# Moving the middle of the dt / cumulative-decay computation from the Vector engine to GpSimd, and reordering the first SSM group's convolution work around it

A Trainium2 kernel in raw Bass, reviewed for correctness before it was run.

## The reference

~~~python
import math
import jax, jax.numpy as jnp
from jax import lax
import numpy as np
D_MODEL = 1024
BATCH = 1
SEQ = 512
DEPTH = 2
DEC_BATCH = 8
DEC_SEQ = 4
PAST_LEN = 2048
PAGE_SIZE = 128
N_META = 16
N_ATTN = (DEPTH + 1) // 2
N_SSM = DEPTH // 2
WINDOW = 128
BLOCK = WINDOW
HEAD_DIM = 128
ATTN_WIDTH = 2 * D_MODEL
N_HEADS = ATTN_WIDTH // HEAD_DIM
N_KV_HEADS = 4
GQA_GROUP = N_HEADS // N_KV_HEADS
ATTN_PROJ = ATTN_WIDTH + 2 * N_KV_HEADS * HEAD_DIM + ATTN_WIDTH
D_INNER = 2 * D_MODEL
SSM_HEAD_DIM = 64
SSM_HEADS = D_INNER // SSM_HEAD_DIM
D_STATE = 128
SSM_GROUPS = 4
CONV_W = 4
CONV_DIM = D_INNER + 2 * SSM_GROUPS * D_STATE
SSM_PROJ = D_INNER + CONV_DIM + SSM_HEADS
SSM_CHUNK = 128
EPS = 1e-6
kernel_name = "swa_sink_mamba2_interleaved_step"
def rmsnorm(x, w):
    xf = x.astype(jnp.float32)
    y = xf * lax.rsqrt(jnp.mean(xf * xf, axis=-1, keepdims=True) + EPS)
    return (y * w.astype(jnp.float32)).astype(x.dtype)
def attn_project(u, w_in, q_norm_w, k_norm_w):
    b, L, _ = u.shape
    proj = u @ w_in
    q, k, v, g = jnp.split(proj, [ATTN_WIDTH, ATTN_WIDTH + N_KV_HEADS * HEAD_DIM,
                                  ATTN_WIDTH + 2 * N_KV_HEADS * HEAD_DIM], axis=-1)
    q = rmsnorm(q.reshape(b, L, N_KV_HEADS, GQA_GROUP, HEAD_DIM), q_norm_w)
    k = rmsnorm(k.reshape(b, L, N_KV_HEADS, HEAD_DIM), k_norm_w)
    v = v.reshape(b, L, N_KV_HEADS, HEAD_DIM)
    return q, k, v, g
def attend_with_sink(q, k, v, mask, sinks):
    s = jnp.einsum('...qkgd,...skd->...kgqs', q, k).astype(jnp.float32) * (HEAD_DIM ** -0.5)
    s = jnp.where(mask, s, -jnp.inf)
    sink = sinks.reshape(N_KV_HEADS, GQA_GROUP)[..., None, None].astype(jnp.float32)
    m = jnp.maximum(jnp.max(s, axis=-1, keepdims=True), sink)
    p = jnp.exp(s - m)
    p = p / (jnp.sum(p, axis=-1, keepdims=True) + jnp.exp(sink - m))
    return jnp.einsum('...kgqs,...skd->...qkgd', p.astype(v.dtype), v)
def swa_prompt(u, w_in, q_norm_w, k_norm_w, sinks, w_out):
    b, L, _ = u.shape
    q, k, v, g = attn_project(u, w_in, q_norm_w, k_norm_w)
    pad = (-L) % BLOCK
    Lp = L + pad
    nb = Lp // BLOCK
    qb = jnp.pad(q, ((0, 0), (pad, 0), (0, 0), (0, 0), (0, 0))).reshape(b, nb, BLOCK, N_KV_HEADS, GQA_GROUP, HEAD_DIM)
    kb = jnp.pad(k, ((0, 0), (pad, 0), (0, 0), (0, 0))).reshape(b, nb, BLOCK, N_KV_HEADS, HEAD_DIM)
    vb = jnp.pad(v, ((0, 0), (pad, 0), (0, 0), (0, 0))).reshape(b, nb, BLOCK, N_KV_HEADS, HEAD_DIM)
    shift = ((0, 0), (1, 0), (0, 0), (0, 0), (0, 0))
    keys = jnp.concatenate([jnp.pad(kb[:, :-1], shift), kb], axis=2)
    vals = jnp.concatenate([jnp.pad(vb[:, :-1], shift), vb], axis=2)
    pos = jnp.arange(Lp).reshape(nb, BLOCK) - pad
    kpos = jnp.concatenate([pos - BLOCK, pos], axis=1)
    diff = pos[:, :, None] - kpos[:, None, :]
    mask = (diff >= 0) & (diff < WINDOW) & (kpos[:, None, :] >= 0)
    o = attend_with_sink(qb, keys, vals, mask[None, :, None, None], sinks)
    o = o.reshape(b, Lp, ATTN_WIDTH)[:, pad:]
    out = (o * jax.nn.silu(g)) @ w_out
    return out, k[:, -WINDOW:], v[:, -WINDOW:]
def swa_sample(u, ck, cv, w_in, q_norm_w, k_norm_w, sinks, w_out):
    b, S, _ = u.shape
    q, k, v, g = attn_project(u, w_in, q_norm_w, k_norm_w)
    wbuf = ck.shape[1]
    keys = jnp.concatenate([ck.astype(k.dtype), k], axis=1)
    vals = jnp.concatenate([cv.astype(v.dtype), v], axis=1)
    qpos = jnp.arange(S)
    kpos = jnp.arange(wbuf + S) - wbuf
    diff = qpos[:, None] - kpos[None, :]
    mask = (diff >= 0) & (diff < WINDOW)
    o = attend_with_sink(q, keys, vals, mask[None, None, None], sinks)
    o = o.reshape(b, S, ATTN_WIDTH)
    out = (o * jax.nn.silu(g)) @ w_out
    return out, keys[:, -wbuf:], vals[:, -wbuf:]
def ssd_chunked(x, dt, A, B, C, init_state, chunk):
    f32 = jnp.float32
    b, L, h, p = x.shape
    g, n = B.shape[2], B.shape[3]
    e = h // g
    c = L // chunk
    xg = x.reshape(b, c, chunk, g, e, p).astype(f32)
    dtg = dt.reshape(b, c, chunk, g, e).astype(f32)
    Bg = B.reshape(b, c, chunk, g, n).astype(f32)
    Cg = C.reshape(b, c, chunk, g, n).astype(f32)
    a_cum = jnp.cumsum(dtg * A.reshape(g, e).astype(f32), axis=2)
    xdt = xg * dtg[..., None]
    seg = a_cum[:, :, :, None] - a_cum[:, :, None, :]
    causal = jnp.tril(jnp.ones((chunk, chunk), dtype=bool))[:, :, None, None]
    decay = jnp.exp(jnp.where(causal, seg, -jnp.inf))
    cb = jnp.einsum('bcign,bcjgn->bcijg', Cg, Bg)
    y_diag = jnp.einsum('bcijg,bcijge,bcjgep->bcigep', cb, decay, xdt)
    decay_to_end = jnp.exp(a_cum[:, :, -1:] - a_cum)
    chunk_states = jnp.einsum('bcjgn,bcjge,bcjgep->bcgepn', Bg, decay_to_end, xdt)
    chunk_decay = jnp.exp(a_cum[:, :, -1])
    def step(s, inp):
        st, dec = inp
        return s * dec[..., None, None] + st, s
    init = init_state.reshape(b, g, e, p, n).astype(f32)
    final, starts = lax.scan(step, init, (jnp.moveaxis(chunk_states, 1, 0), jnp.moveaxis(chunk_decay, 1, 0)))
    starts = jnp.moveaxis(starts, 0, 1)
    y_off = jnp.einsum('bcign,bcgepn,bcige->bcigep', Cg, starts, jnp.exp(a_cum))
    y = (y_diag + y_off).reshape(b, L, h, p)
    return y, final.reshape(b, h, p, n)
def mamba2_mixer(u, conv_state, ssm_state, w_in, conv_w, conv_b, dt_bias, a_log, d_skip, norm_w, w_out):
    b, L, _ = u.shape
    proj = u @ w_in
    z, xbc, dt = jnp.split(proj, [D_INNER, D_INNER + CONV_DIM], axis=-1)
    xbc_full = jnp.concatenate([conv_state.astype(xbc.dtype), xbc], axis=1)
    conv = lax.conv_general_dilated(xbc_full, conv_w[:, None, :].astype(xbc.dtype), (1,), 'VALID',
                                    dimension_numbers=('NWC', 'WIO', 'NWC'),
                                    feature_group_count=CONV_DIM)
    xbc_act = jax.nn.silu(conv + conv_b)
    new_conv = xbc_full[:, -(CONV_W - 1):]
    xs, Bm, Cm = jnp.split(xbc_act, [D_INNER, D_INNER + SSM_GROUPS * D_STATE], axis=-1)
    xh = xs.reshape(b, L, SSM_HEADS, SSM_HEAD_DIM)
    Bm = Bm.reshape(b, L, SSM_GROUPS, D_STATE)
    Cm = Cm.reshape(b, L, SSM_GROUPS, D_STATE)
    dtf = jax.nn.softplus(dt.astype(jnp.float32) + dt_bias.astype(jnp.float32))
    A = -jnp.exp(a_log.astype(jnp.float32))
    chunk = min(SSM_CHUNK, L)
    pad = (-L) % chunk
    pad4 = ((0, 0), (pad, 0), (0, 0), (0, 0))
    y, final = ssd_chunked(jnp.pad(xh, pad4), jnp.pad(dtf, ((0, 0), (pad, 0), (0, 0))), A,
                           jnp.pad(Bm, pad4), jnp.pad(Cm, pad4), ssm_state, chunk)
    y = y[:, pad:] + d_skip.astype(jnp.float32)[:, None] * xh.astype(jnp.float32)
    y = y.reshape(b, L, D_INNER) * jax.nn.silu(z.astype(jnp.float32))
    yg = y.reshape(b, L, SSM_GROUPS, D_INNER // SSM_GROUPS)
    yg = yg * lax.rsqrt(jnp.mean(yg * yg, axis=-1, keepdims=True) + EPS)
    y = (yg.reshape(b, L, D_INNER) * norm_w.astype(jnp.float32)).astype(u.dtype)
    return y @ w_out, new_conv, final.astype(u.dtype)
def setup_inputs(seed: int = 0) -> dict:
    key = jax.random.key(seed)
    ks = jax.random.split(key, 24)
    f32 = jnp.float32
    w_buf = min(WINDOW, PAST_LEN)
    nrm = lambda k, shape, s=1.0: jax.random.normal(k, shape, f32) * s
    dt0 = jnp.exp(jax.random.uniform(ks[15], (N_SSM, SSM_HEADS), f32) * (math.log(0.1) - math.log(0.001)) + math.log(0.001))
    return {
        "x_prompt": nrm(ks[0], (BATCH, SEQ, D_MODEL)),
        "x_sample": nrm(ks[1], (DEC_BATCH, DEC_SEQ, D_MODEL)),
        "cache_k": nrm(ks[2], (N_ATTN, DEC_BATCH, w_buf, N_KV_HEADS, HEAD_DIM)),
        "cache_v": nrm(ks[3], (N_ATTN, DEC_BATCH, w_buf, N_KV_HEADS, HEAD_DIM)),
        "state_conv": nrm(ks[4], (N_SSM, DEC_BATCH, CONV_W - 1, CONV_DIM)),
        "state_ssm": nrm(ks[5], (N_SSM, DEC_BATCH, SSM_HEADS, SSM_HEAD_DIM, D_STATE), 0.1),
        "meta_tokens": nrm(ks[6], (N_META, D_MODEL)),
        "norm_w": 1.0 + nrm(ks[7], (DEPTH, D_MODEL), 0.02),
        "w_attn_in": nrm(ks[8], (N_ATTN, D_MODEL, ATTN_PROJ), D_MODEL ** -0.5),
        "q_norm_w": 1.0 + nrm(ks[9], (N_ATTN, HEAD_DIM), 0.02),
        "k_norm_w": 1.0 + nrm(ks[10], (N_ATTN, HEAD_DIM), 0.02),
        "attn_sinks": nrm(ks[11], (N_ATTN, N_HEADS), 0.5),
        "w_attn_out": nrm(ks[12], (N_ATTN, ATTN_WIDTH, D_MODEL), ATTN_WIDTH ** -0.5),
        "w_ssm_in": nrm(ks[13], (N_SSM, D_MODEL, SSM_PROJ), D_MODEL ** -0.5),
        "conv_w": nrm(ks[14], (N_SSM, CONV_W, CONV_DIM), CONV_W ** -0.5),
        "conv_b": nrm(ks[16], (N_SSM, CONV_DIM), 0.01),
        "dt_bias": dt0 + jnp.log(-jnp.expm1(-dt0)),
        "a_log": jnp.log(jax.random.uniform(ks[17], (N_SSM, SSM_HEADS), f32, 1.0, 16.0)),
        "d_skip": 1.0 + nrm(ks[18], (N_SSM, SSM_HEADS), 0.02),
        "ssm_norm_w": 1.0 + nrm(ks[19], (N_SSM, D_INNER), 0.02),
        "w_ssm_out": nrm(ks[20], (N_SSM, D_INNER, D_MODEL), D_INNER ** -0.5),
    }
def reference(x_prompt, x_sample, cache_k, cache_v, state_conv, state_ssm, meta_tokens, norm_w,
              w_attn_in, q_norm_w, k_norm_w, attn_sinks, w_attn_out, w_ssm_in, conv_w, conv_b,
              dt_bias, a_log, d_skip, ssm_norm_w, w_ssm_out):
    bp = x_prompt.shape[0]
    meta = jnp.broadcast_to(meta_tokens[None].astype(x_prompt.dtype), (bp, N_META, D_MODEL))
    xp = jnp.concatenate([meta, x_prompt], axis=1)
    xs = x_sample
    kp_l, vp_l, ks_l, vs_l = [], [], [], []
    cp_l, sp_l, cs_l, ss_l = [], [], [], []
    for i in range(DEPTH):
        j = i // 2
        hp = rmsnorm(xp, norm_w[i])
        hs = rmsnorm(xs, norm_w[i])
        if i % 2 == 0:
            op, kp, vp = swa_prompt(hp, w_attn_in[j], q_norm_w[j], k_norm_w[j], attn_sinks[j], w_attn_out[j])
            os_, ks_, vs_ = swa_sample(hs, cache_k[j], cache_v[j], w_attn_in[j], q_norm_w[j], k_norm_w[j],
                                       attn_sinks[j], w_attn_out[j])
            kp_l.append(kp); vp_l.append(vp); ks_l.append(ks_); vs_l.append(vs_)
        else:
            zc = jnp.zeros((bp, CONV_W - 1, CONV_DIM), xp.dtype)
            zs = jnp.zeros((bp, SSM_HEADS, SSM_HEAD_DIM, D_STATE), jnp.float32)
            op, cp, sp = mamba2_mixer(hp, zc, zs, w_ssm_in[j], conv_w[j], conv_b[j], dt_bias[j], a_log[j],
                                      d_skip[j], ssm_norm_w[j], w_ssm_out[j])
            os_, cs, ss = mamba2_mixer(hs, state_conv[j], state_ssm[j], w_ssm_in[j], conv_w[j], conv_b[j],
                                       dt_bias[j], a_log[j], d_skip[j], ssm_norm_w[j], w_ssm_out[j])
            cp_l.append(cp); sp_l.append(sp); cs_l.append(cs); ss_l.append(ss)
        xp = xp + op
        xs = xs + os_
    y_prompt = xp[:, N_META:]
    y_sample = xs
    return (y_prompt, y_sample,
            jnp.stack(kp_l), jnp.stack(vp_l), jnp.stack(cp_l), jnp.stack(sp_l),
            jnp.stack(ks_l), jnp.stack(vs_l), jnp.stack(cs_l), jnp.stack(ss_l))
_drawn_inputs = setup_inputs
def setup_inputs(seed=0):
    import zlib
    import numpy as np
    out = dict(_drawn_inputs(seed))
    spreads = {}
    factors = {'q_norm_w': 8.0,
     'attn_sinks': 64.0,
     'conv_b': 3.328,
     'd_skip': 15.302,
     'ssm_norm_w': 12.419}
    for name, (base, spread) in spreads.items():
        noise = np.random.default_rng([zlib.crc32(name.encode()), seed]).standard_normal(out[name].shape)
        drawn = base * np.exp(spread * noise) if base else spread * noise
        out[name] = __import__('jax').numpy.asarray(drawn.astype(out[name].dtype))
    for name, factor in factors.items():
        out[name] = (out[name] * factor).astype(out[name].dtype)
    return out
~~~

## The kernel before

This version passed the check below.

Parts that the change does not touch are left out, as marked.

~~~python
from contextlib import ExitStack
import numpy as np
import concourse.bass as bass
from concourse import mybir
F32 = mybir.dt.float32
F32R = mybir.dt.float32r
ACT = mybir.ActivationFunctionType
ALU = mybir.AluOpType
P = 128
D_MODEL, SEQ, N_META, DEC_B, DEC_S = 1024, 512, 16, 8, 4
PROMPT = N_META + SEQ
SAMPLE = DEC_B * DEC_S
T = PROMPT + SAMPLE
HALF = T // 2
GROUPS = 4
HEADS = 4
WIDTH = HEADS * P
SSM_H = 8
KM = D_MODEL // P
XBC = 2048 + 2 * WIDTH
EPS = 1e-6
COL = [0, 16, 144, 272, 400, 528]
LEN = [16, 128, 128, 128, 128, 32]
ORDER = [5, 0, 1, 2, 3, 4]
UNITS = len(ORDER)
STAGES = 2 * GROUPS
HALO = 3
SEG = HALO + DEC_S
CONV_IN = HALO + PROMPT + DEC_B * SEG
CONV_OUT = CONV_IN - HALO
W_SLAB = 2048
RAW_SLOTS, HI_SLOTS, LO_SLOTS = 2, 3, 2
LO_PIECE = 512
SEG_SLOTS = 3
EARLY = COL[4]
X_AT = 512 - COL[4]
X_PARTS = 4
ROW_AT = {0: (4, 32), 1: (0, 0), 2: (1, 0), 3: (2, 0), 4: (3, 0), 5: (4, 0)}
SQUARED = [1, 2, 3, 4, 0]
WARM = 20
LOW_FROM = 5
STACK = 3 * SAMPLE
TAPS_AT = 1024 - CONV_IN
BAND = P // HEADS
BANDS = P // BAND
BAND_KEYS = P + BAND
SLOTS = N_META + T
C_ID, C_MASK, C_CAUS, C_SMASK, C_LAST, C_BTOK, C_BEND, C_SUM4, C_RESET, C_SATT = np.cumsum(
    [0, 128, BAND_KEYS, 128, 32, 32, 8, 8, SAMPLE, T]).tolist()
PAIRS, PAIR = DEC_B // 2, 2 * DEC_S
OWN_AT = 2 * P
DEC_COLS = OWN_AT + SAMPLE
C_END = C_SATT + DEC_COLS
CST_COLS = C_SATT + 8 * P
NEG = -1e30
def shape_constants():
    c = np.zeros((P, C_END), np.float32)
    i, j = np.arange(P)[:, None], np.arange(P)[None, :]
    c[:, C_ID:C_ID + P] = i == j
    k, r = np.arange(BAND_KEYS)[None, :], i % BAND
    c[:, C_MASK:C_MASK + BAND_KEYS] = np.where((k > r) & (k <= r + P), 0, NEG)
    c[:, C_CAUS:C_CAUS + P] = i <= j
    a, b = np.arange(32)[:, None], np.arange(32)[None, :]
    c[:32, C_SMASK:C_SMASK + 32] = (a <= b) & (a // DEC_S == b // DEC_S)
    c[:32, C_LAST:C_LAST + 32] = a == (b // DEC_S) * DEC_S + DEC_S - 1
    s = np.arange(DEC_B)[None, :]
    c[:STACK, C_BTOK:C_BTOK + 8] = np.tile(a // DEC_S == s, (3, 1))
    c[:32, C_BEND:C_BEND + 8] = a == s * DEC_S + DEC_S - 1
# ... lines 69 to 72 left out
    c[:, C_RESET:C_RESET + T] = reset
    row = np.arange(P)[:, None]
    step, one = row % DEC_S, row // DEC_S % 2
    token = row // SAMPLE * PAIR + row % PAIR
    n = np.arange(2 * P)[None, :]
    c[:, C_SATT:C_SATT + OWN_AT] = np.where((n // P == one) & (n % P > step), 0, NEG)
    m = np.arange(SAMPLE)[None, :]
    c[:, C_SATT + OWN_AT:C_END] = np.where((token // DEC_S == m // DEC_S) & (m % DEC_S <= step), 0, NEG)
    return c
# ... lines 82 to 131 left out
def build(nc, x_prompt, x_sample, cache_k, cache_v, state_conv, state_ssm, meta_tokens, norm_w,
# ... lines 133 to 176 left out
    with ctx:
        top = [nc.sbuf_base + -nc.sbuf_base % 32]
        def at(name, shape, dt=F32, offset=None):
            size = int(np.prod(shape[1:])) * 4
            size += -size % 32
            if offset is None:
                offset, top[0] = top[0], top[0] + size
            assert offset + size <= nc.sbuf_usable_end, (name, offset + size)
# ... lines 185 to 203 left out
        alog = at("alog", [32, 1])
        aneg = at("aneg", [32, 1])
        aexp = at("aexp", [32, 1])
        base = top[0]
# ... lines 208 to 280 left out
        conv_new = at("conv_new", [27, 768], offset=where["seg1"])
        t1, t2, t3, t4 = (at(f"dt_t{i}", [32, T], offset=where["y"] + 4 * T * i) for i in range(4))
        dtT = at("dtT", [32, T], offset=where["z"])
        aT = at("aT", [32, T], offset=where["z"] + 4 * T)
        ea_in = at("ea_in", [SAMPLE, 2, 16, SAMPLE], offset=where["z"] + 8 * T)
        xsum = at("xsum", [P, T], offset=where["vT"])
# ... lines 287 to 289 left out
        pp = ctx.enter_context(nc.psum_tensor("pp", [P, 2, 512], F32))
        pS = ctx.enter_context(nc.psum_tensor("pS", [P, 2, 512], F32))
        pT_ = ctx.enter_context(nc.psum_tensor("pT_", [P, 2, 512], F32))
        pO = ctx.enter_context(nc.psum_tensor("pO", [P, 2, 512], F32))
# ... lines 294 to 297 left out
        def sem(name):
            return ctx.enter_context(nc.semaphore(name))
# ... lines 300 to 302 left out
        s_x = [sem(f"x_in{i}") for i in range(X_PARTS)]
        s_xs = sem("xs_in")
        tsq_ready = sem("tsq_ready")
        w_raw = [sem(f"w_raw{i}") for i in range(RAW_SLOTS)]
        w_hi, w_lo = sem("w_hi"), sem("w_lo")
        p_done, p_evac = sem("p_done"), sem("p_evac")
        par_tr, par_ready, ones_ready = sem("par_tr"), sem("par_ready"), sem("ones_ready")
        x_tr, x_ready, h_ready = sem("x_tr"), sem("x_ready"), sem("h_ready")
        high_x = sem("high_x")
        sqx_ready, ssx_done, rs_ready = sem("sqx_ready"), sem("ssx_done"), sem("rs_ready")
        ksq_ready, kss_done, rk_ready, k_ready = sem("ksq_ready"), sem("kss_done"), sem("rk_ready"), sem("k_ready")
        kc_in, vc_in, kct_tr, kct_ready = sem("kc_in"), sem("vc_in"), sem("kct_tr"), sem("kct_ready")
        tok_tr, tok_ready, kv_out, cache_out = sem("tok_tr"), sem("tok_ready"), sem("kv_out"), sem("cache_out")
        sq_ready, ssq_done, c_ready = sem("sq_ready"), sem("ssq_done"), sem("c_ready")
        s_done, soft_a, exp_done, p_ready = sem("s_done"), sem("soft_a"), sem("exp_done"), sem("p_ready")
        t_done, pt_ready, pv_done, o_ready = sem("t_done"), sem("pt_ready"), sem("pv_done"), sem("o_ready")
        silu_ready, og_ready, og_hi, og_lo = sem("silu_ready"), sem("og_ready"), sem("og_hi"), sem("og_lo")
        dve_step, act_step = sem("dve_step"), sem("act_step")
        neg_a, qs_ready, qs_squared = sem("neg_a"), sem("qs_ready"), sem("qs_squared")
        sm_zero, sums_picked = sem("sm_zero"), sem("sums_picked")
        o_rows_ready, o_turned = sem("o_rows_ready"), sem("o_turned")
        dt_e, dt_u, dt_ln, a_ready, a_out = (sem(n) for n in ("dt_e", "dt_u", "dt_ln", "a_ready", "a_out"))
        dt_tr, dt_tok, last_done, last_ready, dec_ready = (sem(n) for n in ("dt_tr", "dt_tok", "last_done", "last_ready", "dec_ready"))
        decin_ready = sem("decin_ready")
        ci_in, hal_tr, conv_done, act_ready = sem("ci_in"), sem("hal_tr"), sem("conv_done"), sem("act_ready")
        cn_tr, cn_new, cn_out = sem("cn_tr"), sem("cn_new"), sem("cn_out")
        e_in = [sem(f"e_in{i}") for i in range(SEG_SLOTS)]
        ec_in = [sem(f"ec_in{i}") for i in range(2)]
        ec_ready, yoff_read = sem("ec_ready"), sem("yoff_read")
        clamped, decayed = sem("clamped"), sem("decayed")
        b_ready, bmask_ready = sem("b_ready"), sem("bmask_ready")
        skip_ready = sem("skip_ready")
        sx_ready = sem("sx_ready")
        l_done, m_done = sem("l_done"), sem("m_done")
        a_done, xw_done, b_done = sem("a_done"), sem("xw_done"), sem("b_done")
        st_done, d_done = sem("st_done"), sem("d_done")
        sn_in = [sem(f"sn_in{i}") for i in range(DEC_B)]
        sn_out = [sem(f"sn_out{i}") for i in range(DEC_B)]
        c_zero, c_own_ready, yo_copied = sem("c_zero"), sem("c_own_ready"), sem("yo_copied")
        str_done, sT_ready, outer_done, sn_done, yo_done = (
            sem(n) for n in ("str_done", "sT_ready", "outer_done", "sn_done", "yo_done"))
        yz_ready, sqy_ready, ssy_done, rg_ready, yn_ready = (
            sem(n) for n in ("yz_ready", "sqy_ready", "ssy_done", "rg_ready", "yn_ready"))
        fs_tr, fs_ready, fs_out = sem("fs_tr"), sem("fs_ready"), sem("fs_out")
        yt_done, yout_ready = sem("yt_done"), sem("yout_ready")
        x_scaled = sem("x_scaled")
        y_out = [sem(f"y_out{i}") for i in range(2)]
        ident = cst[:, C_ID:C_ID + P]
        conv_wc = lambda tap, tile: par[:, tap * 24 + tile:tap * 24 + tile + 1]
# ... lines 352 to 423 left out
        def _(sp):
# ... lines 425 to 493 left out
            for g in range(GROUPS):
# ... lines 495 to 512 left out
                if g == 0:
                    load_slabs(slab_no[("x", s, 1)] + 1)
                    sp.wait_ge(a_ready, 1)
                    sp.dma_start(a_scratch, aT[:, :]).then_inc(a_out, 16)
                load_slabs(slab_no[("z", s, 1)] + 1)
                sp.wait_ge(conv_done, 6 * (g + 1))
                for b in (6, 7):
                    load_state(b)
# ... lines 521 to 554 left out
        def _(pool):
            pool.memset(ones[:, :], 1.0).then_inc(ones_ready, 1)
            pool.memset(eps[:, 0:1], EPS).then_inc(ones_ready, 1)
            pool.memset(eps[:, 1:2], EPS * P).then_inc(ones_ready, 1)
            pool.memset(c_own[:, :], 0.0).then_inc(c_zero, 1)
            for i in range(2):
                pool.memset(sm[i][:, :], 0.0).then_inc(sm_zero, 1)
            done = [0]
            beside_soft = {slab_no[("kv", s + 1, 0)] if s + 1 < GROUPS else slab_no[("out", s, 0)]: s
                           for s in range(GROUPS)}
            def split_lo(upto):
                while done[0] < upto:
                    n = done[0]
                    m = slab_elems[slabs[n][0]]
                    pool.wait_ge(w_hi, n + 1)
                    if n >= LO_SLOTS and n < len(slabs) - RAW_SLOTS:
                        pool.wait_ge(p_done, slab_done(n - LO_SLOTS))
                    for c in range(0, m, LO_PIECE):
                        piece = slice(c, c + LO_PIECE)
                        if n in beside_soft and c in (0, m // 2):
                            pool.wait_ge(soft_a, UNITS * beside_soft[n] + (5 if c else 4))
                        ins = pool.tensor_tensor(low_buf(n)[:, piece], raw[n % RAW_SLOTS][:, piece],
                                                 high_buf(n)[:, piece].bitcast(F32), ALU.subtract)
                    ins.then_inc(w_lo, 1)
                    done[0] += 1
            def decay_state(g, u):
                if u >= 2:
                    pool.wait_ge(b_done, UNITS * g + u + 1)
                    pool.wait_ge(st_done, 5 * g + u - 1)
                    k = ORDER[u] - 1
                    st = state[:, :].rearrange("p (e d) -> p e d", e=SSM_H)
                    by = ealast[:, k, SSM_H * g:SSM_H * (g + 1)].unsqueeze(2).to_broadcast([P, SSM_H, 64])
                    pool.tensor_tensor(st, st, by, ALU.mult).then_inc(decayed, 1)
            for i, (rounded, ready) in enumerate(((first_hi, first_lo), (w_hi, w_lo))):
                cols = slice(i * P, (i + 1) * P)
                lo, src, hi = (slab_view(b[0], "kv") for b in (w_lo_buf, raw, w_hi_buf))
                pool.wait_ge(rounded, 1)
                if i:
                    pool.wait_ge(h_ready, KM)
                for k in range(0, KM, 4):
                    ins = pool.tensor_tensor(lo[:, k:k + 4, cols], src[:, k:k + 4, cols],
                                             hi[:, k:k + 4, cols].bitcast(F32), ALU.subtract)
                ins.then_inc(ready, 1)
            done[0] = 1
            split_lo(slab_no[("out", GROUPS - 1, 1)] + 1)
            for k in range(1, KM - 2):
                pool.wait_ge(sqx_ready, k + 1)
                if k > 1:
                    pool.wait_ge(sx_ready, k - 1)
                first = sqx[0] if k == 1 else xsum
                pool.tensor_tensor(xsum[:, :], first[:, :], sqx[k % 2][:, :], ALU.add).then_inc(sx_ready, 1)
                if k == 3:
                    split_lo(slab_no[("dt", GROUPS, 0)] + 1)
            for g in range(GROUPS):
                s = GROUPS + g
                split_lo(slab_no[("z", s, 1)] + (1 if g else 0))
                for u in range(UNITS):
                    if g == 0 and u == 1:
                        pool.wait_ge(conv_done, 6)
                        split_lo(slab_no[("z", s, 1)] + 1)
                    if g + 1 == GROUPS and u == 3:
                        split_lo(slab_no[("z", s, 1)] + 3)
                    if g + 1 < GROUPS and u == 2:
                        split_lo(slab_no[("z", s, 1)] + 2)
                    decay_state(g, u - 1)
                decay_state(g, UNITS - 1)
                if g + 1 < GROUPS:
                    split_lo(slab_no[("z", s, 1)] + 3)
            assert done[0] == len(slabs), (done[0], len(slabs))
        @block.scalar
        def _(act):
            done = [0]
            steps = [0]
            def link(ins):
                steps[0] += 1
                ins.then_inc(act_step, 1)
                act.wait_ge(act_step, steps[0])
            def split_hi(count=1):
                for _ in range(count):
                    n = done[0]
                    m = slab_elems[slabs[n][0]]
                    act.wait_ge(w_raw[n % RAW_SLOTS], raw_target[n])
                    if n + 1 == len(slabs):
# ... lines 638 to 842 left out
            link(act.activation(aexp[:, :], alog[:, :], ACT.Exp))
            act.activation(aneg[:, :], aexp[:, :], ACT.Copy, scale=-1.0).then_inc(neg_a, 1)
            split_hi()
            for k in range(4):
# ... lines 847 to 852 left out
            act.wait_ge(p_evac, tile_done("dt", GROUPS, 0))
            link(act.activation(t2[:, :], t1[:, :], ACT.Abs, bias=dtb[:, :]))
            link(act.activation(t1[:, :], t1[:, :], ACT.Relu, bias=dtb[:, :]))
            act.activation(t2[:, :], t2[:, :], ACT.Exp, scale=-1.0).then_inc(dt_e, 1)
            act.wait_ge(dt_u, 1)
            link(act.activation(t4[:, :], t3[:, :], ACT.Ln))
            act.activation(aT[:, :], t4[:, :], ACT.Exp, scale=-1.0).then_inc(dt_ln, 1)
            split_hi()
            def silu_conv(g, i):
                k = 6 * g + i
                if i == 2 and g:
                    act.wait_ge(ssy_done, 2 * g)
                act.wait_ge(conv_done, k + 1)
                dst = bc[:, i, :] if i < 2 else xc[:, i - 2, :]
                b = conv_bc(conv_tile(g, i))
# ... lines 868 to 1039 left out
        def _(pe):
# ... lines 1041 to 1093 left out
            def sum_tokens():
                pe.wait_ge(tsq_ready, len(SQUARED))
                for c in range(6):
                    rows = slice(ROW_AT[c][1], ROW_AT[c][1] + LEN[c])
                    col = c % 5
                    mm = pe.matmul(fO[:, X_AT + COL[c]:X_AT + COL[c] + LEN[c]],
                                   ssum[rows, col:col + 1].to_broadcast([LEN[c], P]), ident[rows, rows],
                                   start=True, stop=True)
                mm.then_inc(ssx_done, 1)
# ... lines 1103 to 1150 left out
            def sum_q(s):
# ... lines 1152 to 1157 left out
                for half, (t0, t1) in enumerate(((0, 9 * BAND), (9 * BAND, 17 * BAND))):
                    for h in range(HEADS):
                        mm = pe.matmul(pT_[BAND * h:BAND * (h + 1), half, 0:t1 - t0], ones[:, 0:BAND],
                                       sq[h][:, t0:t1], start=True, stop=True)
                mm.then_inc(ssq_done, 1)
            def scores(s, u):
# ... lines 1164 to 1301 left out
            def part_a(g, u):
# ... lines 1303 to 1309 left out
                if v:
                    pe.wait_ge(xw_done, v)
                if u == 1:
                    pe.wait_ge(sn_done, DEC_B * (g + 1))
# ... lines 1314 to 1318 left out
            def start_states(g, fill):
# ... lines 1320 to 1328 left out
                for pair in range(DEC_B // 2):
# ... lines 1330 to 1342 left out
                    for i in range(2):
                        if pair:
                            pe.wait_ge(sn_done, DEC_B * g + 2 * pair + i - 1)
                        else:
                            pe.wait_ge(xw_done, UNITS * g + 1)
                            pe.wait_ge(bmask_ready, g + 1)
                        for t in (2 * i, 2 * i + 1):
# ... lines 1350 to 1362 left out
            def part_b(g, u):
                c, v = ORDER[u], UNITS * g + u
                n = LEN[c]
                cols = slice(COL[c], COL[c] + n)
                pe.wait_ge(xw_done, v + 1)
                if c:
                    pe.wait_ge(m_done, 5 * g + seg_no(u) + 1)
# ... lines 1370 to 1390 left out
            def sum_y(g, part):
                tk = part_of(g, part)
                pe.wait_ge(xw_done, UNITS * (g + 1))
                for t in range(HEADS):
                    pe.wait_ge(sqy_ready, 8 * g + 4 * part + t + 1)
# ... lines 1396 to 1404 left out
            for g in range(GROUPS):
# ... lines 1406 to 1426 left out
                if g == 0:
                    pe.wait_ge(a_ready, 1)
                    for i, src in enumerate((dtT, aT)):
                        for c in range(6):
                            mm = pe.transpose(pS[0:LEN[c], 1, i * 192 + c * 32:i * 192 + c * 32 + 32],
# ... lines 1432 to 1435 left out
                if g == 0:
                    pe.wait_ge(dt_tok, 3)
                    pe.wait_ge(decin_ready, 1)
                    pe.matmul(pS[:, 1, 0:128], ident[:, P - 1:P].to_broadcast([P, P]),
                              tok2[:, 1, 1:5, :], start=True, stop=True)
                    pe.matmul(pS[:, 1, 128:160], ident[0:16, 15:16].to_broadcast([16, P]),
                              tok2[0:16, 1, 0, :], start=True, stop=True)
                    pe.matmul(pS[0:32, 1, 160:192], cst[0:32, C_LAST:C_LAST + 32], tok2[0:32, 1, 5, :],
# ... lines 1444 to 1457 left out
                project("z", s, *part.pop(0))
                pe.wait_ge(conv_done, 6 * (g + 1))
                if g:
                    pe.wait_ge(d_done, 5 * g)
# ... lines 1462 to 1511 left out
        def _(dve):
# ... lines 1513 to 1517 left out
            def split_x(k):
                link(dve.tensor_scalar(h_hi[:, k, :], x[:, k, :], norm_c(0, k), None, ALU.mult))
                dve.scalar_tensor_tensor(h_lo[:, k, :], x[:, k, :], norm_c(0, k),
                                         h_hi[:, k, :].bitcast(F32), ALU.mult, ALU.subtract).then_inc(h_ready, 1)
# ... lines 1522 to 1531 left out
            def scaled_q(s, h):
                low, tk = bank("q", s, h, 0), span("q", s, 0)
                twice = lambda t: t[:, 0:N_META].unsqueeze(1).to_broadcast([P, 2, N_META])
                dve.tensor_tensor(q[:, 0, h, :].rearrange("p (i r) -> p i r", i=2), twice(low), twice(rs), ALU.mult)
                by_band = lambda t: t.rearrange("p (b r) -> p b r", r=BAND)
# ... lines 1537 to 1552 left out
            def pick_sums(s):
                dve.wait_ge(ssq_done, 2 * s + 2)
                picked = sq[0][:, 0:17 * BAND].rearrange("p (j r) -> p j r", r=BAND)
                for half, j, n in ((0, 0, 9), (1, 9, 8)):
                    own = cst[:, C_SUM4:C_SUM4 + BAND].unsqueeze(1).to_broadcast([P, n, BAND])
                    ins = dve.tensor_tensor(picked[:, j:j + n, :],
                                            pT_[:, half, 0:n * BAND].rearrange("p (j r) -> p j r", r=BAND),
# ... lines 1560 to 1562 left out
            def soft_max(s, u):
# ... lines 1564 to 1568 left out
                if v >= 2:
                    dve.wait_ge(t_done, v - 1)
                sink = sink_rows[:, s:s + 1] if c == 5 else sinks[:, s:s + 1].to_broadcast([P, w])
                for j in range(w):
                    if c == 5:
# ... lines 1574 to 1582 left out
                link(dve.tensor_tensor(msk[:, 0:w], mxc[:, 0:w], sink, ALU.max))
                dve.tensor_scalar(nm[:, b, 0:w], msk[:, 0:w], -1.0, None, ALU.mult)
                dve.tensor_tensor(ds[:, b, 0:w], sink, msk[:, 0:w], ALU.subtract).then_inc(soft_a, 1)
            def normalise(s, u):
# ... lines 1587 to 1591 left out
                for j in range(w):
                    p = weights_of(c, b, j)
                    ins = dve.tensor_scalar(p, p, rden[:, j:j + 1], None, ALU.mult)
                ins.then_inc(p_ready, 1)
            for s in range(GROUPS):
# ... lines 1597 to 1603 left out
                link(dve.scalar_tensor_tensor(kT[:, :], kn[:, :], kw, rk[:, :], ALU.mult, ALU.mult))
                dve.tensor_scalar(kq[:, :], kT[:, :], qw, None, ALU.mult).then_inc(k_ready, 1)
                for h in range(HEADS):
                    scaled_q(s, h)
# ... lines 1608 to 1672 left out
                    dve.scalar_tensor_tensor(h_lo[:, k, :], x[:, k, :], norm_c(1, k), h_hi[:, k, :].bitcast(F32),
                                             ALU.mult, ALU.subtract).then_inc(h_ready, 1)
            for k in (KM - 2, KM - 1):
                dve.wait_ge(sqx_ready, k + 1)
                dve.wait_ge(sx_ready, k - 1)
                dve.tensor_tensor(xsum[:, :], xsum[:, :], sqx[k % 2][:, :], ALU.add).then_inc(sx_ready, 1)
            dve.wait_ge(rs_ready, 2)
            dve.memset(rb[0][:, 0:HALO], 0.0)
            dve.memset(rb[1][:, 0:HALO], 0.0)
            link(dve.memset(rb[2][:, 0:HALO], 0.0))
            dve.wait_ge(s_late, 64)
            dve.wait_ge(p_done, tile_done("dt", GROUPS, 0))
            for half in range(2):
                tk = slice(half * HALF, (half + 1) * HALF)
                dve.tensor_tensor(t1[:, tk], bank("dt", GROUPS, 0, half)[0:32], rs[0:32, tk],
                                  ALU.mult).then_inc(p_evac, 1)
            def dt_first():
                dve.wait_ge(dt_e, 1)
                link(dve.tensor_scalar(t3[:, :], t2[:, :], 1.0, None, ALU.add))
                dve.tensor_scalar(dtT[:, :], t3[:, :], -1.0, None, ALU.add).then_inc(dt_u, 1)
            def dt_second():
                dve.wait_ge(dt_u, 1)
                link(dve.tensor_tensor(dtT[:, :], t2[:, :], dtT[:, :], ALU.subtract))
                dve.wait_ge(dt_ln, 1)
                link(dve.tensor_tensor(dtT[:, :], dtT[:, :], aT[:, :], ALU.mult))
            def dt_third():
                link(dve.tensor_tensor(dtT[:, :], dtT[:, :], t4[:, :], ALU.add))
                link(dve.tensor_tensor(dtT[:, :], dtT[:, :], t1[:, :], ALU.add))
                dve.wait_ge(neg_a, 1)
                link(dve.tensor_scalar(t1[:, :], dtT[:, :], aneg[:, :], None, ALU.mult))
                dve.tensor_tensor_scan(aT[:, :], cst[0:32, C_RESET:C_RESET + T], t1[:, :], 0.0,
                                       ALU.mult, ALU.add).then_inc(a_ready, 1)
            def conv_in(g, i, half):
                r = rb[i % 3]
                kind, tile = ("bc", i) if i < 2 else ("x", i - 2)
                new = r[:, HALO + PROMPT:CONV_IN].rearrange("p (b s) -> p b s", s=SEG)
                b = bank(kind, GROUPS + g, tile, half)
                if half == 0:
                    if 6 * g + i >= 3:
                        dve.wait_ge(conv_done, 6 * g + i - 2)
                    if g and i == 2:
                        dve.memset(r[:, 0:HALO], 0.0)
                    dve.tensor_tensor(r[:, HALO:HALO + HALF], b, rs[:, 0:HALF], ALU.mult).then_inc(p_evac, 1)
                    return
                m = PROMPT - HALF
                dve.tensor_tensor(r[:, HALO + HALF:HALO + PROMPT], b[:, 0:m], rs[:, HALF:PROMPT], ALU.mult)
                dve.tensor_tensor(new[:, :, HALO:SEG], b[:, m:HALF].rearrange("p (b s) -> p b s", b=DEC_B),
                                  rs[:, PROMPT:T].rearrange("p (b s) -> p b s", b=DEC_B),
                                  ALU.mult).then_inc(p_evac, 1)
            def conv_tap(g, i, tap):
                k = 6 * g + i
                r, w, ct = rb[i % 3], taps_of(k), conv_tile(g, i)
                if tap == 0:
                    new = r[:, HALO + PROMPT:CONV_IN].rearrange("p (b s) -> p b s", s=SEG)
# ... lines 1727 to 1735 left out
                    dve.tensor_copy(cn[:, at_, HALO:27].rearrange("p (b s) -> p b s", b=DEC_B), new[:, :, DEC_S:SEG])
                    link(dve.tensor_scalar(w[:, 0:CONV_OUT], r[:, 0:CONV_OUT], conv_wc(0, ct), None, ALU.mult))
                    return
                ins = dve.scalar_tensor_tensor(w[:, 0:CONV_OUT], r[:, tap:tap + CONV_OUT], conv_wc(tap, ct),
# ... lines 1740 to 1742 left out
                else:
                    ins.then_inc(conv_done, 1)
            def conv_taps(g, i):
                for tap in range(4):
                    conv_tap(g, i, tap)
            def conv_last(g):
# ... lines 1749 to 1751 left out
                def taps(c0, c1):
                    ins = dve.tensor_scalar(w[:, c0:c1], r[:, c0:c1], conv_wc(0, ct), None, ALU.mult)
                    for tap in range(1, 4):
                        link(ins)
                        ins = dve.scalar_tensor_tensor(w[:, c0:c1], r[:, tap + c0:tap + c1], conv_wc(tap, ct),
                                                       w[:, c0:c1], ALU.mult, ALU.add)
                    return ins
                conv_in(g, i, 0)
                dve.wait_ge(act_ready, k - 1)
                dve.tensor_copy(new[:, :, 0:HALO], pS[:, 0, 3 * 24:4 * 24].rearrange("p (b s) -> p b s", b=DEC_B))
                dve.wait_ge(p_evac, half_no[("x", GROUPS + g, 3, 0)] + 1)
                taps(0, HALF)
                conv_in(g, i, 1)
                dve.wait_ge(p_evac, half_no[("x", GROUPS + g, 3, 1)] + 1)
                dve.tensor_copy(cn[:, 3, 0:HALO], r[:, PROMPT:PROMPT + HALO])
                dve.tensor_copy(cn[:, 3, HALO:27].rearrange("p (b s) -> p b s", b=DEC_B), new[:, :, DEC_S:SEG])
                taps(HALF, CONV_OUT).then_inc(conv_done, 1)
            def conv(g, i):
                conv_in(g, i, 0)
                conv_in(g, i, 1)
                conv_taps(g, i)
            def heads(t, n):
                return t.rearrange("p (e d) -> p e d", e=SSM_H)
            def per_head(t, n, d=64):
                return t.unsqueeze(2).to_broadcast([n, SSM_H, d])
            def end_by_dt(m, c0, c1):
                return dve.tensor_tensor(wend[0:m, c0:c1, :], wend[0:m, c0:c1, :], tok2[0:m, 0, c0:c1, :], ALU.mult)
            def prepare(g, u):
# ... lines 1780 to 1789 left out
                if c == 5:
# ... lines 1791 to 1800 left out
                    dve.tensor_tensor(heads(xdt[0:n, b, :], n), heads(pS[0:n, 1, :], n),
                                      per_head(tok2[0:n, 0, c, hs], n), ALU.mult).then_inc(xw_done, 1)
                    if g == 0:
                        end_by_dt(16, 0, 1)
# ... lines 1805 to 1811 left out
                dve.tensor_tensor(heads(xw[0:n, b, :], n), heads(pS[0:n, 1, :], n),
                                  per_head(wend[0:n, c, hs], n), ALU.mult).then_inc(xw_done, 1)
            def mix(g, u):
                c, v = ORDER[u], UNITS * g + u
                n = LEN[c]
                dve.wait_ge(l_done, 5 * g + seg_no(u) + 1)
                dve.wait_ge(xw_done, v + 1)
                e = seg[seg_no(u) % SEG_SLOTS][0:n, :, 0:n]
                dve.tensor_tensor(e, e, cbm[0:n, v % 2, 0:n].unsqueeze(1).to_broadcast([n, SSM_H, n]),
                                  ALU.mult).then_inc(m_done, 1)
            def new_state(g, u):
# ... lines 1823 to 1883 left out
                if t == 0:
                    dve.wait_ge(rg_ready, 2 * GROUPS - 1)
                if t >= 2:
                    dve.wait_ge(x_scaled, t - 1)
                dve.tensor_tensor(scaled_y[:, t % 2, :], bank("out", STAGES - 1, t, 0), rg_last[:, tk],
                                  ALU.mult).then_inc(p_evac, 1)
            def add_scaled(t):
                tk, j = span("out", STAGES - 1, 0), half_no[("out", STAGES - 1, t, 0)]
                dve.wait_ge(p_evac, j + 1)
                dve.tensor_tensor(x[:, t, tk], x[:, t, tk], scaled_y[:, t % 2, :],
                                  ALU.add).then_inc(x_scaled, 1)
            for g in range(GROUPS):
                s = GROUPS + g
                if g == 0:
                    dt_first()
                    conv_in(g, 0, 0)
                    dt_second()
                    conv_in(g, 0, 1)
                    conv_taps(g, 0)
                    conv_in(g, 1, 0)
                    conv_in(g, 1, 1)
                    conv_taps(g, 1)
                    conv_in(g, 2, 0)
                    conv_in(g, 2, 1)
                    conv_taps(g, 2)
                    conv_in(g, 3, 0)
                else:
                    conv_tap(g, 0, 0)
                    conv_in(g, 2, 0)
                    conv_tap(g, 0, 1)
                    conv_tap(g, 0, 2)
                    conv_in(g, 2, 1)
                    conv_tap(g, 0, 3)
                    norm_y(g - 1, 0)
                    conv_in(g, 3, 0)
                    conv_tap(g, 1, 0)
                    conv_tap(g, 1, 1)
                    norm_y(g - 1, 1)
                    conv_in(g, 3, 1)
                    conv_tap(g, 1, 2)
                    conv_tap(g, 1, 3)
                    conv_in(g, 4, 0)
                    conv_tap(g, 2, 0)
                    conv_tap(g, 2, 1)
                    conv_in(g, 4, 1)
                    conv_tap(g, 2, 2)
                    conv_tap(g, 2, 3)
                    conv_in(g, 5, 0)
                    low_y(g - 1, 0)
                    conv_in(g, 5, 1)
                if g == 0:
                    dt_third()
                    conv_in(g, 3, 1)
                    conv_taps(g, 3)
                if g:
                    for n, (t, half) in enumerate(out_order(s - 1)):
                        add_out(s - 1, t, (half,))
                        if n < 2:
                            low_y(g - 1, 1, (2 * n, 2 * n + 1))
                        elif n < 14:
                            conv_tap(g, 3 + (n - 2) // 4, (n - 2) % 4)
                if g == 0:
                    dve.wait_ge(dt_tr, 1)
                    dve.wait_ge(dt_tok, 3)
                    end = cst[0:32, C_BEND:C_BEND + 8].unsqueeze(1).to_broadcast([32, 16, DEC_B])
                    for i in range(2):
                        a_s = tok2[0:32, 1, 5, :].rearrange("p (t e) -> p e t", e=2)[:, i, :]
                        dve.tensor_tensor(ea_in[:, i, :, :], a_s.unsqueeze(2).to_broadcast([32, 16, SAMPLE]),
                                          ident[0:32, 0:32].unsqueeze(1).to_broadcast([32, 16, SAMPLE]), ALU.mult)
                        ins = dve.tensor_tensor(dec_in[:, i, :, :], a_s.unsqueeze(2).to_broadcast([32, 16, DEC_B]),
                                                end, ALU.mult)
                    ins.then_inc(decin_ready, 1)
                    conv(g, 4)
                    dve.wait_ge(last_done, 1)
                    dve.tensor_tensor(wend[:, 1:5, :], pS[:, 1, 0:128].rearrange("p (c h) -> p c h", c=4),
                                      tok2[:, 1, 1:5, :], ALU.subtract)
                    dve.tensor_tensor(wend[0:16, 0, :], pS[0:16, 1, 128:160], tok2[0:16, 1, 0, :], ALU.subtract)
                    dve.tensor_tensor(wend[0:32, 5, :], pS[0:32, 1, 160:192], tok2[0:32, 1, 5, :],
                                      ALU.subtract).then_inc(last_ready, 1)
                    conv_last(g)
                part = z_order(s)
                def evac_z():
                    t, half = part.pop(0)
                    tk = span("z", s, half)
                    dve.tensor_tensor(z[:, t, tk], bank("z", s, t, half), rs[:, tk], ALU.mult).then_inc(p_evac, 1)
                if g == 0:
                    dve.wait_ge(a_out, 16)
                    dve.wait_ge(dt_tr, 1)
                evac_z()
                prepare(g, 0)
                evac_z()
                for pair in range(DEC_B // 2):
                    for i in range(2):
                        dve.wait_ge(outer_done, DEC_B * g + 2 * pair + i + 1)
                        for b in (2 * pair, 2 * pair + 1):
                            for t in (2 * i, 2 * i + 1):
                                st = s_in[b][:, t, :]
# ... lines 1981 to 1991 left out
                for u in range(2, UNITS):
# ... lines 1993 to 1999 left out
                    elif g + 1 < GROUPS:
                        conv_in(g + 1, 0, u - 4)
                    if u > 2:
                        add_skip(g, u - 1)
                if g + 1 < GROUPS:
                    gate_y(g, 0)
                    conv_in(g + 1, 1, 0)
                    new_state(g, UNITS - 1)
                    conv_in(g + 1, 1, 1)
                    add_skip(g, UNITS - 1)
                    gate_y(g, 1)
# ... lines 2011 to 2029 left out
_INS = ["x_prompt", "x_sample", "cache_k", "cache_v", "state_conv", "state_ssm", "meta_tokens", "norm_w",
        "w_attn_in", "q_norm_w", "k_norm_w", "attn_sinks", "w_attn_out", "w_ssm_in", "conv_w", "conv_b",
        "dt_bias", "a_log", "d_skip", "ssm_norm_w", "w_ssm_out"]
_OUTS = [(1, 512, 1024), (8, 4, 1024), (1, 1, 128, 4, 128), (1, 1, 128, 4, 128), (1, 1, 3, 3072),
         (1, 1, 32, 64, 128), (1, 8, 128, 4, 128), (1, 8, 128, 4, 128), (1, 8, 3, 3072), (1, 8, 32, 64, 128)]
def kernel(**inputs):
# ... lines 2036 to 2039 left out
    for name in _INS + ["consts"]:
        a = np.ascontiguousarray(shape_constants() if name == "consts" else inputs[name])
        arrays[f"in_{name}"] = a
        args.append(nc.dram_tensor(f"in_{name}", a.shape, mybir.dt.from_np(a.dtype), kind="ExternalInput").ap())
    for i, shape in enumerate(_OUTS):
        args.append(nc.dram_tensor(f"out_{i}", shape, F32, kind="ExternalOutput").ap())
    args.append(nc.dram_tensor("a_scratch", (32, T), F32, kind="Internal").ap())
# ... lines 2047 to 2050 left out
~~~

## The change

The softplus tail that forms dt (two adds) and the product with A are elementwise passes over `[32, T]` that sit on the Vector engine's busy path at the start of the SSM layer. The change hands them to GpSimd, with `dt_mid` passing `dtT` over and `dt_sum` chaining the three operations and handing the product back. The Vector engine then keeps only the scan, which moves ahead of `conv_taps(g, 2)` so that `a_ready` comes sooner. The first half of convolution tile 4 is evacuated earlier, and GpSimd's split of the second z slab now waits for the first `xw_done` instead of the sixth `conv_done`.

~~~diff
--- before.py
+++ after.py
@@ -323,8 +323,9 @@
         o_rows_ready, o_turned = sem("o_rows_ready"), sem("o_turned")
         dt_e, dt_u, dt_ln, a_ready, a_out = (sem(n) for n in ("dt_e", "dt_u", "dt_ln", "a_ready", "a_out"))
         dt_tr, dt_tok, last_done, last_ready, dec_ready = (sem(n) for n in ("dt_tr", "dt_tok", "last_done", "last_ready", "dec_ready"))
         decin_ready = sem("decin_ready")
+        dt_mid, dt_sum = sem("dt_mid"), sem("dt_sum")
         ci_in, hal_tr, conv_done, act_ready = sem("ci_in"), sem("hal_tr"), sem("conv_done"), sem("act_ready")
         cn_tr, cn_new, cn_out = sem("cn_tr"), sem("cn_new"), sem("cn_out")
         e_in = [sem(f"e_in{i}") for i in range(SEG_SLOTS)]
         ec_in = [sem(f"ec_in{i}") for i in range(2)]
@@ -604,14 +605,22 @@
                 first = sqx[0] if k == 1 else xsum
                 pool.tensor_tensor(xsum[:, :], first[:, :], sqx[k % 2][:, :], ALU.add).then_inc(sx_ready, 1)
                 if k == 3:
                     split_lo(slab_no[("dt", GROUPS, 0)] + 1)
+            pool.wait_ge(dt_mid, 1)
+            pool.wait_ge(dt_ln, 1)
+            pool.tensor_tensor(dtT[:, :], dtT[:, :], t4[:, :], ALU.add).then_inc(dt_sum, 1)
+            pool.wait_ge(dt_sum, 1)
+            pool.tensor_tensor(dtT[:, :], dtT[:, :], t1[:, :], ALU.add).then_inc(dt_sum, 1)
+            pool.wait_ge(neg_a, 1)
+            pool.wait_ge(dt_sum, 2)
+            pool.tensor_tensor(t1[:, :], dtT[:, :], aneg[:, :].to_broadcast([32, T]), ALU.mult).then_inc(dt_sum, 1)
             for g in range(GROUPS):
                 s = GROUPS + g
                 split_lo(slab_no[("z", s, 1)] + (1 if g else 0))
                 for u in range(UNITS):
                     if g == 0 and u == 1:
-                        pool.wait_ge(conv_done, 6)
+                        pool.wait_ge(xw_done, 1)
                         split_lo(slab_no[("z", s, 1)] + 1)
                     if g + 1 == GROUPS and u == 3:
                         split_lo(slab_no[("z", s, 1)] + 3)
                     if g + 1 < GROUPS and u == 2:
@@ -1693,14 +1702,11 @@
             def dt_second():
                 dve.wait_ge(dt_u, 1)
                 link(dve.tensor_tensor(dtT[:, :], t2[:, :], dtT[:, :], ALU.subtract))
                 dve.wait_ge(dt_ln, 1)
-                link(dve.tensor_tensor(dtT[:, :], dtT[:, :], aT[:, :], ALU.mult))
+                dve.tensor_tensor(dtT[:, :], dtT[:, :], aT[:, :], ALU.mult).then_inc(dt_mid, 1)
             def dt_third():
-                link(dve.tensor_tensor(dtT[:, :], dtT[:, :], t4[:, :], ALU.add))
-                link(dve.tensor_tensor(dtT[:, :], dtT[:, :], t1[:, :], ALU.add))
-                dve.wait_ge(neg_a, 1)
-                link(dve.tensor_scalar(t1[:, :], dtT[:, :], aneg[:, :], None, ALU.mult))
+                dve.wait_ge(dt_sum, 3)
                 dve.tensor_tensor_scan(aT[:, :], cst[0:32, C_RESET:C_RESET + T], t1[:, :], 0.0,
                                        ALU.mult, ALU.add).then_inc(a_ready, 1)
             def conv_in(g, i, half):
                 r = rb[i % 3]
@@ -1904,8 +1910,9 @@
                     conv_in(g, 1, 1)
                     conv_taps(g, 1)
                     conv_in(g, 2, 0)
                     conv_in(g, 2, 1)
+                    dt_third()
                     conv_taps(g, 2)
                     conv_in(g, 3, 0)
                 else:
                     conv_tap(g, 0, 0)
@@ -1931,11 +1938,11 @@
                     conv_in(g, 5, 0)
                     low_y(g - 1, 0)
                     conv_in(g, 5, 1)
                 if g == 0:
-                    dt_third()
                     conv_in(g, 3, 1)
                     conv_taps(g, 3)
+                    conv_in(g, 4, 0)
                 if g:
                     for n, (t, half) in enumerate(out_order(s - 1)):
                         add_out(s - 1, t, (half,))
                         if n < 2:
@@ -1952,9 +1959,10 @@
                                           ident[0:32, 0:32].unsqueeze(1).to_broadcast([32, 16, SAMPLE]), ALU.mult)
                         ins = dve.tensor_tensor(dec_in[:, i, :, :], a_s.unsqueeze(2).to_broadcast([32, 16, DEC_B]),
                                                 end, ALU.mult)
                     ins.then_inc(decin_ready, 1)
-                    conv(g, 4)
+                    conv_in(g, 4, 1)
+                    conv_taps(g, 4)
                     dve.wait_ge(last_done, 1)
                     dve.tensor_tensor(wend[:, 1:5, :], pS[:, 1, 0:128].rearrange("p (c h) -> p c h", c=4),
                                       tok2[:, 1, 1:5, :], ALU.subtract)
                     dve.tensor_tensor(wend[0:16, 0, :], pS[0:16, 1, 128:160], tok2[0:16, 1, 0, :], ALU.subtract)
~~~

## The check

The check is the build for the chip, then a run in the instruction-level simulator with its race detector on. The run must end, and the outputs must be finite and agree with the reference within bounds. The ways it can end:

A. it passes
B. a data race: two accesses to the same memory (SBUF, PSUM or DRAM) that nothing orders, a PSUM bank conflict among them
C. a semaphore race: a wait that different increments can meet, or an increment or clear that is not ordered with a wait and can change what the wait sees
D. deadlock or hang: instructions wait on each other for ever, whether the build finds the cycle, the simulator stops, or the run times out
E. NaN or inf turns up in an output or on the way
F. wrong values: finite, but they differ from the reference by more than the check allows
G. a read of memory that was never written or still holds another tile's data, or an access out of bounds
H. the build refuses the kernel: no space, an operand or instruction that the hardware rules do not allow, or a check of the builder such as low-precision accumulation
I. the chip stops the program with an error

## The review, before the run

The largest risk is the place of the new block in GpSimd's in-order program, so the cross-engine order comes first.

**Pool before group 0.** In the xsum loop, at `k == 3`, Pool runs `split_lo(slab_no[("dt", GROUPS, 0)] + 1)`. That leaves `done[0]` just past the dt slab. Every later slab of stage 4 up to z0 (bc, x0, x1, z0) is split by `split_lo(slab_no[("z", s, 1)] + (1 if g else 0))` inside `for g`. The new `pool.wait_ge(dt_mid, 1)` stands in front of that call.

**Who raises dt_mid.** It is raised only at the end of `dt_second()`. The Vector engine's group 0 order is `dt_first()`, `conv_in(g, 0, 0)`, `dt_second()`. `conv_in(0, 0, 0)` reads `bank("bc", GROUPS, 0, 0)`. It has no visible `p_done` wait of its own, so `bank` must hold it until PE finishes the first bc half.

**What bc needs.** PE's bc projection uses the low part of the bc weights, which only Pool makes (`ins.then_inc(w_lo, 1)`).

If bc follows dt in the slab list, the cycle closes:
- Pool waits for `dt_mid`.
- The Vector engine waits for bc's `p_done`.
- PE waits for bc's `w_lo`.
- Pool has not reached that split.

**Is bc after dt?** The list itself is left out, but three things point that way.
- The Vector engine evacuates dt before any bc half, and `p_evac` counts in projection order.
- With `LO_SLOTS` = 2, a dt slab directly after out1 reuses out0's low buffer. That fits a split at `k == 3`, when output tiles 0–3 are finished.
- If bc came before dt, the `k == 3` call would wait on all of out1 while the sum still needs k = 4 and 5.

In the old version Pool went straight to the bc split, so the same Vector order was harmless. `dt_second` could have been moved ahead of `conv_in(g, 0, 0)`, or the Pool block placed after bc's split, but neither was done.

**Second doubtful place.** `conv_in(g, 4, 0)` now precedes `decin_ready`. PE waits for `decin_ready` before its last-row matmuls. If x tile 2 half 0 is projected after that wait, this is another cycle. The gap between PE's two `if g == 0` blocks leaves room for the projection earlier, so this is less likely. The buffer is safe: `rb[1]` needs `conv_done` 2, already issued by the Vector engine.

**Pool's z1 wait.** `xw_done` 1 comes from `prepare(0, 0)`. The first z halves should need only z0, already split, so this looks reachable, though `z_order` is not shown.

**Data ordering, found safe.**
- `dtT`: the Vector engine writes it, then `dt_mid`; the Pool adds are chained by `dt_sum` 1 and 2; PE reads after `a_ready`, which follows `dt_sum` 3.
- `t4` and `t1`: ACT's writes finish under `link` before `dt_ln`, which Pool waits for.
- `t1` rewritten by Pool: its reader is complete at `dt_sum` 2, and the scan reads after 3.
- `aT`: the Vector engine's read completes at `dt_mid`, so the scan may overwrite it.
- `aneg`: ordered by `neg_a`.
- Aliases in `y` and `z`: later writers follow the Vector engine's wait on `dt_sum` 3 or `a_ready`; `evac_z` still waits `a_out` and `dt_tr`.
- Pool read-after-write: the Trainium skill's GPSIMD Engine Reference says consecutive Pool instructions are no barrier between cores, and each step here has its own wait.

**Counts.** `dt_mid` gets 1 and is waited at 1. `dt_sum` gets 3 increments from one chain and is waited at 1, 2, 3, so no other increment can meet a wait. The visible semaphores number about 135 after adding two; the skill's Quick Reference gives 256 on the core, of which some are reserved.

**Shapes and numerics.** All operands are SBUF, `[32, T]` fp32, and the broadcast of `aneg` is legal in form. The operations and their order are unchanged, so values should match.

Least trusted: `pool.wait_ge(dt_mid, 1)` ahead of the bc split.

A 0.16, B 0.04, C 0.02, D 0.73, E 0.01, F 0.01, G 0.01, H 0.015, I 0.005.
Forecast: D.

## The result

The version deadlocked.

~~~text
DeadlockException: Deadlock detected!
simulate(): machine quiescent with 7 timeline(s) still parked — deadlock:
  core 0 I-11606: parked on SemWait { wait: SyncWait { sync_type: semaphore, id: 119, ant_name: Some("p_done"), wait_mode: sem_ge_imm, wait_value: Some(147), wait_reg: None }, receive_overhead_ns: 7 }
  core 0 I-11608: parked on DeviceAcquire { device: Engine { engine: DVE, component: WAIT_STAGE }, role: OTHER, parts: DeviceParts { mask: 65535, mode: 0 } }
  core 0 I-11610: parked on DeviceAcquire { device: Engine { engine: DVE, component: WAIT_STAGE }, role: OTHER, parts: DeviceParts { mask: 65535, mode: 0 } }
  core 0 I-1860: parked on SemWait { wait: SyncWait { sync_type: semaphore, id: 116, ant_name: Some("w_raw1"), wait_mode: sem_ge_imm, wait_value: Some(304), wait_reg: None }, receive_overhead_ns: 4 }
  core 0 I-410: parked on SemWait { wait: SyncWait { sync_type: semaphore, id: 118, ant_name: Some("w_lo"), wait_mode: sem_ge_imm, wait_value: Some(30), wait_reg: None }, receive_overhead_ns: 0 }
  core 0 I-6480: parked on SemWait { wait: SyncWait { sync_type: semaphore, id: 118, ant_name: Some("w_lo"), wait_mode: sem_ge_imm, wait_value: Some(30), wait_reg: None }, receive_overhead_ns: 12 }
  core 0 I-951: parked on SemWait { wait: SyncWait { sync_type: semaphore, id: 178, ant_name: Some("dt_mid"), wait_mode: sem_ge_imm, wait_value: Some(1), wait_reg: None }, receive_overhead_ns: 8 }
  Core 0: PL waits for DVE, DVE waits for PE, PE waits for PL.
  Core 0: PL is stuck at I-951 (EventSemaphore, just before kernel.py:611): dt_mid (Sem178) is 0 and must be >= 1. DVE I-11611 (TensorTensor, kernel.py:1706) would add 1, but comes 3 instructions after I-11606, where DVE is stuck.
  Core 0: DVE is stuck at I-11606 (TensorTensor, kernel.py:1721): p_done (Sem119) is 146 and must be >= 147. PE I-6504 (Matmult, kernel.py:1098) would add 1, but comes 24 instructions after I-6480, where PE is stuck; 143 more instructions would add to it.
  Core 0: PE is stuck at I-6480 (EventSemaphore, just before kernel.py:1096): w_lo (Sem118) is 29 and must be >= 30. PL I-963 (TensorTensor, kernel.py:577) would add 1, but comes 9 instructions after I-951, where PL is stuck; 27 more instructions would add to it.
  Core 0: SP is stuck at I-410 (DMACopy, kernel.py:440): w_lo (Sem118) is 29 and must be >= 30. PL I-963 (TensorTensor, kernel.py:577) would add 1, but comes 9 instructions after I-951, where PL is stuck; 27 more instructions would add to it.
[cut]
~~~

## The repair

A later version passed the same check. Against the failing version:

~~~diff
--- before.py
+++ after.py
@@ -600,18 +600,19 @@
             split_lo(slab_no[("out", GROUPS - 1, 1)] + 1)
             for k in range(1, KM - 2):
                 pool.wait_ge(sqx_ready, k + 1)
                 if k > 1:
                     pool.wait_ge(sx_ready, k - 1)
                 first = sqx[0] if k == 1 else xsum
                 pool.tensor_tensor(xsum[:, :], first[:, :], sqx[k % 2][:, :], ALU.add).then_inc(sx_ready, 1)
                 if k == 3:
                     split_lo(slab_no[("dt", GROUPS, 0)] + 1)
+            split_lo(slab_no[("bc", GROUPS, 0)] + 1)
             pool.wait_ge(dt_mid, 1)
             pool.wait_ge(dt_ln, 1)
             pool.tensor_tensor(dtT[:, :], dtT[:, :], t4[:, :], ALU.add).then_inc(dt_sum, 1)
             pool.wait_ge(dt_sum, 1)
             pool.tensor_tensor(dtT[:, :], dtT[:, :], t1[:, :], ALU.add).then_inc(dt_sum, 1)
             pool.wait_ge(neg_a, 1)
             pool.wait_ge(dt_sum, 2)
             pool.tensor_tensor(t1[:, :], dtT[:, :], aneg[:, :].to_broadcast([32, T]), ALU.mult).then_inc(dt_sum, 1)
             for g in range(GROUPS):
~~~

## Why

The fault is the place of `pool.wait_ge(dt_mid, 1)` in GpSimd's program. It stands after the `xsum` loop and before `for g in range(GROUPS)`, so it comes ahead of the first `split_lo` call that goes past the dt slab.

Code order on the three engines:

- **GpSimd.** The `dt_mid` wait, I-951, comes first. The report places it just before kernel.py:611, the first moved add. The next `w_lo` increment, I-963 in `split_lo`, comes 9 instructions later.
- **Vector.** Group 0 runs `dt_first()`, `conv_in(g, 0, 0)`, `dt_second()`. I-11606 at kernel.py:1721 comes first. Counting from kernel.py:1706, the `dt_mid` line, 1721 is the half-0 multiply in `conv_in`. I-11611, which adds `dt_mid`, comes 3 instructions later.
- **TensorE.** The wait for `w_lo` >= 30, I-6480, comes first. The matmul that adds to `p_done`, I-6504, comes 24 instructions later.

Each engine therefore stops ahead of what the next one needs. GpSimd waits for the Vector engine's `dt_mid`. The Vector engine waits for TensorE's `p_done` 147, which stands at 146. TensorE waits for GpSimd's `w_lo` 30, which stands at 29.

The 29 can be matched to a slab, though the list is left out. `w_lo` gets one increment from the opening loop, after which `done[0] = 1`. It then gets one per slab in `split_lo`, so `w_lo` equals `done[0]`. The last call before the block is `split_lo(slab_no[("dt", GROUPS, 0)] + 1)`, so the dt slab is number 28. TensorE needs the low part of slab 29, the next one, which only the group loop would split.

In the earlier version GpSimd went from the `xsum` loop straight to `split_lo(slab_no[("z", s, 1)] + (1 if g else 0))`. The same Vector order did no harm there.

The other parked engines are not part of the reported cycle. SP, I-410, also waits for `w_lo` 30. I-1860 waits on `w_raw1`, a wait that `split_hi` makes on ScalarE. This fits a raw slot that SP has not refilled, but the lines that set 304 are left out.

The repair adds one line, `split_lo(slab_no[("bc", GROUPS, 0)] + 1)`, before the `dt_mid` wait. GpSimd now makes the low part that TensorE needs before it parks. TensorE can finish the first bc half, the Vector engine can pass `conv_in(g, 0, 0)` and reach `dt_second`, and `dt_mid` arrives. This is a cure: it removes one edge of the cycle and takes away no wait. The later slabs stay behind the block. That is harmless on the Vector side, because everything after `dt_second` comes after the `dt_mid` increment.

The rest of the change is untouched by the repair and stands in the passing version. That covers the `dt_sum` chain, the `aneg` broadcast, the moved `dt_third()`, the early `conv_in(g, 4, 0)` and the wait on `xw_done`. None of them is the fault.

The slab list, `bank` and `project` are left out. That slab 29 is bc itself therefore rests on the operand `b` of the stuck instruction, set in `conv_in` by `b = bank(kind, GROUPS + g, tile, half)` with kind "bc" for i < 2, and on the repair's success. The values 146 and 147 cannot be counted from the printed lines. The report is cut after SP's line.

## On a chip

It would hang a chip as well: the cycle is made of the kernel's own semaphore waits and in-order engine programs, not of a checker's rule. The Trainium skill's Debugging Trainium Hangs page lists an unsatisfiable set of semaphore waits as a cause of hangs; the chip run itself is not run.

## The review in hindsight

The review was right, and in the right place. The deciding step was to read GpSimd's program past the moved block and ask which work now waits behind it: "The new `pool.wait_ge(dt_mid, 1)` stands in front of that call." It then followed the raiser of `dt_mid` back through `conv_in(g, 0, 0)` to TensorE, and from there to `w_lo`. That is the cycle the tool reports.

It inferred that bc follows dt, since the slab list is left out, and said so. The counts bear this out: `w_lo` stood at 29 with the dt slab already split. Its guess that `bank` waits on `p_done` is confirmed by the stuck instruction at kernel.py:1721.

One of its two suggested remedies, placing the GpSimd block after bc's split, is in effect the repair. The other, moving `dt_second` ahead of `conv_in(g, 0, 0)`, is not run. Its second doubtful place, the early `conv_in(g, 4, 0)`, and its question about `xw_done` were both closed by the passing version, which keeps those lines.

## What to carry to other kernels

When work moves to another engine, list what that engine's program does after the new wait, and check that none of it is needed, even through a third engine, to raise the semaphore waited on. An engine that feeds others, such as one that prepares weight slabs, must do the feeding its signaller depends on before it parks. Trace from the increment back through everything earlier in the signalling engine's program, because an unrelated step in front of it counts as a dependency.
